# A change to a kernel

A Trainium2 kernel in raw Bass. Each change is traced through the code before it is run; then its result is given, and at the end why.

## The inputs

From the reference program:

~~~python
D_MODEL = 1024
BATCH = 1
SEQ = 256
DEPTH = 2
DEC_BATCH = 8
DEC_SEQ = 8
PAST_LEN = 1024
PAGE_SIZE = 128
H_A = 6
H_B = 6
H_C = 4
N_HEADS_TOT = H_A + H_B + H_C
D_HEAD = D_MODEL // N_HEADS_TOT
D_MIX = N_HEADS_TOT * D_HEAD
D_C = D_HEAD // 2
H_IDX = 8
D_IDX = D_HEAD
TOPK_MAX = 256
DIL_CFG = ((128, 1), (512, 4), (2048, 16))
A_WIN = 2048
N_BUCKETS = 32
MAX_DIST = 128
D_FF = 4 * D_MODEL
Q_BLOCK = 128
DN_ALPHA = (2 * DEPTH) ** 0.25
DN_BETA = (8 * DEPTH) ** -0.25
LN_EPS = 1e-5
PROJ_SIZES = (H_A * D_HEAD, H_A * D_HEAD, H_A * D_HEAD,
              H_B * D_HEAD, H_B * D_HEAD, H_B * D_HEAD,
              H_IDX * D_IDX, D_IDX, H_IDX,
              H_C * 2 * D_C, H_C * 2 * D_C, H_C * 2 * D_C)
N_IN = sum(PROJ_SIZES)
kernel_name = 'hybrid_dilated_dsa_diff_decoder'
~~~

The reference program's inputs, by name, type and shape:

~~~text
x_prompt: float32 [1, 256, 1024]
x_sample: float32 [8, 8, 1024]
cache_a_k: float32 [2, 8, 1024, 6, 64]
cache_a_v: float32 [2, 8, 1024, 6, 64]
cache_b_k: float32 [2, 80, 128, 6, 64]
cache_b_v: float32 [2, 80, 128, 6, 64]
cache_b_ik: float32 [2, 80, 128, 64]
cache_c_k: float32 [2, 80, 128, 4, 2, 32]
cache_c_v: float32 [2, 80, 128, 4, 64]
page_table: int32 [8, 8]
c_prompt: float32 [1, 1024]
c_sample: float32 [8, 1024]
rel_bias: float32 [32, 16]
w_ada_mix: float32 [2, 1024, 3072]
b_ada_mix: float32 [2, 3072]
w_in: float32 [2, 1024, 3656]
lam: float32 [2, 4, 32]
subln_g: float32 [2, 64]
w_o: float32 [2, 1024, 1024]
ln1_g: float32 [2, 1024]
ln1_b: float32 [2, 1024]
w_ada_mlp: float32 [2, 1024, 3072]
b_ada_mlp: float32 [2, 3072]
w_up: float32 [2, 1024, 4096]
w_down: float32 [2, 4096, 1024]
ln2_g: float32 [2, 1024]
ln2_b: float32 [2, 1024]
~~~

## The kernel

This version passes the check below. Parts that the changes do not touch are left out, as marked.

~~~python
import math
from contextlib import ExitStack
import numpy as np
import concourse.bass as bass
from concourse import mybir
F32 = mybir.dt.float32
BF16 = mybir.dt.bfloat16
I32 = mybir.dt.int32
ALU = mybir.AluOpType
ACT = mybir.ActivationFunctionType
AX_X = mybir.AxisListType.X
ds = bass.ds
P = 128
D = 1024
KD = D // P
DEPTH = 2
TP = 256
NB = 8
NT = 8
TS = NB * NT
T = TP + TS
PAST = 1024
L = PAST + NT
PAGE = 128
NPG = PAST // PAGE
N_PHYS = 80
HA = HB = 6
HC = 4
HI = 8
H = HA + HB + HC
DH = 64
DC = 32
FF = 4096
NCOND = 1 + NB
TOPK_P = min(256, TP // 4)
TOPK_S = min(256, L // 4)
ALPHA = (2 * DEPTH) ** 0.25
EPS = 1e-5
FAR = -1e30
TAKEN = -3e38
LAM_INIT = [0.8 - 0.6 * math.exp(-0.3 * l) for l in range(DEPTH)]
QI, QA, QB, QC, KA, KB, KC, KI, WI = 0, 4, 7, 10, 12, 15, 18, 20, 21
NZ = 22
VA, VB, VC = 0, 384, 768
ADA_T, V_T, FEAT_T, WO_T, UP_T, DOWN_T = 24, 8, 20, 8, 32, 32
RING = 4
V_AT = ADA_T
FEAT_AT = V_AT + V_T
ADA2_AT = FEAT_AT + FEAT_T
WO_AT = ADA2_AT + ADA_T
UP_AT = WO_AT + WO_T
DOWN_AT = UP_AT + UP_T
TILES = DOWN_AT + DOWN_T
AT = {"mix": 0, "v": V_AT, "feat": FEAT_AT, "mlp": ADA2_AT, "wo": WO_AT, "up": UP_AT, "down": DOWN_AT}
def some(kind, l, first, last):
    return [(kind, l, i) for i in range(first, last)]
def weave(dense, ada):
    out, taken = [], 0
    for n, d in enumerate(dense):
        upto = len(ada) // 2 * (n + 1) // len(dense) * 2
        out += [d, *ada[taken:upto]]
        taken = upto
    return out
INDEXED = [QI + i for i in range(4)]
FEATS = [QA, QA + 1, QA + 2, KA, KA + 1, KA + 2, QC, KC]
LATE = [QC + 1, KC + 1, QB, QB + 1, QB + 2, KB, KB + 1, KB + 2]
MADE = INDEXED + [KI, WI] + FEATS + LATE
MADE_AT = {m: n for n, m in enumerate(MADE)}
BESIDE = [(some("mix", 0, 16, ADA_T) if l == 0 else []) + some("mlp", l, 0, 16) for l in range(DEPTH)]
GAP = [some("mlp", l, 16, 20) for l in range(DEPTH)]
def mlp_tiles(l):
    dense = some("up", l, 0, UP_T) + some("down", l, 0, DOWN_T)
    mix = some("mix", l + 1, 0, ADA_T) if l + 1 < DEPTH else []
    return dense[:4] + weave(dense[4:8], some("mlp", l, 20, ADA_T)) + weave(dense[8:60], mix) + dense[60:]
def proj_tiles(l):
    dense = [("feat", l, m) for m in FEATS] + some("v", l, 0, V_T)
    return dense[:1] + weave(dense[1:13], BESIDE[l]) + dense[13:]
START = [2, 1]
DOTS = [{6: 2, 7: 2, 8: 3, 9: 3, 10: 3, 11: 3}, {5: 2, 6: 2, 7: 2, 8: 2, 9: 2, 10: 3, 11: 3}]
def dots_behind(l, n):
    upto = [sum(c for m, c in DOTS[l].items() if m < x) for x in (n, n + 1)]
    return range(*upto)
FIRST = some("mix", 0, 0, 16)
INDEX = [[("feat", l, m) for m in INDEXED] for l in range(DEPTH)]
PROJ = [proj_tiles(l) for l in range(DEPTH)]
MID = [[("feat", l, m) for m in LATE] for l in range(DEPTH)]
MIXOUT = [some("wo", l, 0, WO_T) for l in range(DEPTH)]
MLP = [mlp_tiles(l) for l in range(DEPTH)]
STREAM = FIRST + [t for l in range(DEPTH) for t in (*INDEX[l], *PROJ[l], *MID[l], *MIXOUT[l], *GAP[l], *MLP[l])]
PLACE = {t: n for n, t in enumerate(STREAM)}
DIST0 = L - 1
NDIST = DIST0 + P
REP = 16
G = 32
RC = 2 * G
A_W = NPG * HA * DH
ROW = 1024
K_AT, CK_AT, CV_AT, V_AT_ = 0, NPG * 384, NPG * 512, NPG * 640
SLOT = NPG * ROW
CHECKED = "every page number was checked where the indexer's keys of the first layer were loaded"
UNITS = 2 * NB
ITEMS = 16
PAGES = NPG * 16
PAIRS = NB // 2
P_ADA, P_LN, P_SUB, P_NLAM, P_COEF = 0, 48, 80, 81, 82
NPAR = 83
AT_O = [0, 1, 2, 4, 5, 6, 3, 7]
class Signal:
    def __init__(self, sem, per, depth=0, each=1):
        self.sem, self.per, self.each, self.spare = sem, per, each, depth * each
    def done(self, l, n):
        return (l * self.per + n + 1) * self.each + self.spare
    def free(self, l, n):
        return (l * self.per + n + 1) * self.each
class Unit:
    def __init__(self, n):
        self.n, self.b, self.s, self.second = n, n % NB, n % 2, n >= NB
        self.q, self.k, self.qc, self.kc = (QB, KB, QC + 1, KC + 1) if self.second else (QA, KA, QC, KC)
        self.v, self.vc = (VB, VC + P) if self.second else (VA, VC)
        self.o = 4 if self.second else 0
SLOTS = [*([n] for n in range(13)), [13, 14], [15], [ITEMS]]
def item(n):
    qt, g = n % 2, (6, 0, 1, 2, 7, 3, 4, 5)[n // 2]
    return qt, g, (P if qt == 0 else TP), (2 if g < 6 else 4)
def repeat(ap, n):
    return bass.AP(ap.tensor, ap.offset, [*[list(x) for x in ap.ap], [0, n]])
def program(nc, a, out):
    ctx = ExitStack()
    with ctx:
        def sb(name, shape, dt=F32):
            return ctx.enter_context(nc.sbuf_tensor(name, shape, dt))
        def sem(name):
            return ctx.enter_context(nc.semaphore(name))
# ... lines 134 to 160 left out
        S = sb("S", [P, 2, L])
        znew = sb("znew", [P, 2 * (TS - NT) + NT])
        ptbuf = sb("ptbuf", [P, 9 * P])
        PT = ptbuf[:, :].rearrange("p (j r) -> p j r", j=9)
# ... lines 165 to 210 left out
        dist_s = nc.dram_tensor("dist_sample", [H, REP, NDIST], F32, kind="Internal").ap()
        psf = ctx.enter_context(nc.psum_tensor("psf", [P, 8 * 512], F32))
# ... lines 213 to 304 left out
        N_FIRST = 16 * len(first)
        N_CONST = 16 * len(consts)
        N_DIST = 16 * (HA + HB + 2 * HC + P // REP)
        UNIT = [Unit(n) for n in range(UNITS)]
        def used(t):
            return PLACE[t] + 1
        def in_bank(m):
            return bank[(2, 5, 6, 7)[m]]
        def late_bank(i):
            return bank[5 if i else 3]
        def gn_bank(c):
            return bank[(4, 2)[c]]
        def v_bank(g, tt):
            return (0, 1, 5, 6)[2 * g + tt]
        def up_bank(m):
            return bank[(5, 6, 0, 1)[m] if m < 4 else 6 + m % 2]
        def wo_bank(m):
            return bank[(5, 6, 0, 1)[m % 4]]
        def mean_bank(j):
            return bank[(2, 0)[j]]
        def square_bank(j):
            return bank[(7, 1)[j]]
        def ada_group(t):
            kind, l, i = t
            return 12 * l + (6 if kind == "mlp" else 0) + i // 4
        def loaded(l, u):
            i = u.n // 2
            return (128 + 4 * PAGES) * l + (128 + PAGES * (i - 3) if u.second else 32 * (i + 1))
        @block.sync
        def _(sp):
            def load(t):
                kind, l, i = t
                n = PLACE[t]
                if n >= RING:
                    sp.wait_ge(tile_used, n - RING + 1)
                sp.dma_start(ring[:, n % RING].rearrange("p k m -> p (k m)"),
                             a["tiles"][l * TILES + AT[kind] + i]).then_inc(ld_w[n % RING], 16)
            def copy_cache(l, n):
                b, p0 = n // 4, 32 * (n % 4)
                sp.dma_start(out["cache_a"][l * NB + b, p0:p0 + 32, :],
                             a["cache_a"][l * NB + b, p0:p0 + 32, :]).then_inc(st_a, 16)
            def pages(b, why=None):
                sp.sem_inc(passed, 1)
                _, at = nc.values_load_multi_w_load_instructions(ptab[0:1, ds(b * NPG, NPG)], [mybir.EngineType.SP],
                                                                 min_val=0, max_val=N_PHYS - 1,
                                                                 skip_runtime_bounds_check_because=why)
                return at
            def load_pages(l, at, pool, w0, dst, signal):
                for j in range(NPG):
                    sp.dma_start(dst[:, j, :], pool[ds(at[j] + l * N_PHYS, 1), :, w0:w0 + dst.shape[2]]
                                 .rearrange("o p w -> (o p) w")).then_inc(signal, 16)
            def load_ik(l, b):
                load_pages(l, pages(b), a["pool_ik"], 0, ik[b], ld_ik[b])
            def load_a(l, u, half, *fours):
                for e in fours:
                    n, at = A_W // 2, (K_AT, V_AT_)[half]
                    sp.dma_start(kv[:, u.s, at + n * e:at + n * e + n],
                                 a["cache_a"][l * NB + u.b, :, half * A_W + n * e:half * A_W + n * e + n]
                                 ).then_inc((ld_k, ld_v)[half][u.s], 16)
            def load_b(l, u, at, half):
                load_pages(l, at, a["pool_bv" if half else "pool_bk"], 0, (k_in, v_in)[half][u.s], (ld_k, ld_v)[half][u.s])
            def load_c(l, u, at, half):
                load_pages(l, at, a["pool_cv" if half else "pool_ck"], P * u.second, (ck_in, cv_in)[half][u.s],
                           (ld_ck, ld_cv)[half][u.s])
# ... lines 369 to 392 left out
            for l in range(DEPTH):
# ... lines 394 to 406 left out
                for t in PROJ[l]:
                    load(t)
                    if t[0] == "mix" or t[0] == "mlp":
                        if l == 0 and d > 3 and biases < N_DIST // 16:
                            sp.wait_ge(st_dist, 16)
                            load_bias(biases)
                            load_bias(biases + 1)
                            biases += 2
                        continue
                    if l == 0 and d < 2:
                        load_ik(l, d + 2)
                    if d in (2, 3):
                        if l == 0 and d == 2:
                            sp.wait_ge(st_dist, 16)
                        load_a(l, UNIT[0], 0, d - 2)
# ... lines 422 to 440 left out
                def load_keys(u, at):
                    if u.second:
                        load_b(l, u, at, 0)
                    else:
                        load_a(l, u, 0, 0, 1)
                        load_c(l, u, at, 0)
# ... lines 447 to 449 left out
                for u in UNIT[:-2]:
                    then, after = UNIT[u.n + 2], UNIT[u.n + 3] if u.n + 3 < UNITS else None
                    at, was = pages(after.b, CHECKED) if after else None, at
                    if after:
                        sp.wait_ge(u_s.sem, u_s.done(l, u.n + 1))
                        load_keys(after, at)
                    if u.n + RING - 1 < len(MID[l]):
                        load(MID[l][u.n + RING - 1])
                    sp.wait_ge(u_o.sem, u_o.done(l, u.n))
# ... lines 459 to 469 left out
                for t in MLP[l]:
                    load(t)
                    if t[0] == "up" or t[0] == "down":
                        if d == 4:
                            sp.wait_ge(v_set.sem, v_set.done(l, 7))
# ... lines 475 to 477 left out
                        if d == 8:
                            sp.wait_ge(z_set.sem, z_set.done(l, NZ - 1))
                            sp.dma_start(out["z"][l], zT[:, KA:KI + 1, :]).then_inc(st_state, 16)
                        if d % 2 == 1 and d > 3:
                            copy_cache(l, d // 2 - 2)
                        if l + 1 < DEPTH and 8 <= d < 24 and d % 2 == 0:
                            load_ik(l + 1, d // 2 - 4)
                        d += 1
# ... lines 486 to 503 left out
            def modulate_sample(scale, add, k):
                hs = hT[:, k, TP:T].rearrange("p (b t) -> p b t", t=NT)
                pool.tensor_tensor(hs, xT[:, k, TP:T].rearrange("p (b t) -> p b t", t=NT),
                                   repeat(scale[:, k, 1:NCOND], NT), ALU.mult)
                pool.drain()
                pool.tensor_tensor(hs, hs, repeat(add[:, k, 1:NCOND], NT), ALU.add).then_inc(h_sample.sem, 1)
# ... lines 510 to 547 left out
        def _(act):
# ... lines 549 to 556 left out
            def ada_out(t):
                n = ada_group(t)
                act.wait_ge(tile_used, used(t))
                if n:
                    act.wait_ge(ada_tp, n)
                act.activation(adarow[:], bank[3], ACT.Copy).then_inc(ada_row, 1)
# ... lines 563 to 568 left out
            def pages(b, why=None):
                act.sem_inc(passed, 1)
                _, at = nc.values_load_multi_w_load_instructions(ptab[0:1, ds(b * NPG, NPG)],
                                                                 [mybir.EngineType.Activation], min_val=0, max_val=N_PHYS - 1,
                                                                 skip_runtime_bounds_check_because=why)
                return at
            def load_ik(b):
                at = pages(b)
                for j in range(NPG):
                    act.dma_start(ik[b][:, j, :], a["pool_ik"][ds(at[j], 1)].rearrange("o p w -> (o p) w")
                                  ).then_inc(ld_ik[b], 16)
# ... lines 580 to 583 left out
            for l in range(DEPTH):
                if l:
                    act.wait_ge(st_state, 48 * l)
                def feature(m, ps):
                    act.wait_ge(tile_used, used(("feat", l, m)))
                    act.activation(zT[:, m, :], ps[:, 0:T], ACT.Copy, scale=zscale[:, m:m + 1]).then_inc(z_set.sem, 1)
# ... lines 590 to 598 left out
                def dots(n):
                    w = P if n < HI else TP
                    act.wait_ge(pd_ps.sem, pd_ps.done(l, n))
                    act.wait_ge(pd_acc.sem, pd_acc.free(l, n))
                    act.activation(S[:, n % 4 // 2, 256 * (n % 2):256 * (n % 2) + w], bank[5 + n % 2][:, 0:w], ACT.Relu
                                   ).then_inc(pd_relu.sem, 1)
                def sample_dots(i):
                    act.wait_ge(sd_ps.sem, sd_ps.done(l, i))
                    act.wait_ge(sc_ps.sem, sc_ps.free(l, i))
                    act.activation(S[:, i % 2, 0:PAST], psf[:, 5 * 512:5 * 512 + PAST], ACT.Relu).then_inc(sd_relu.sem, 1)
                def beside(n):
                    d = n - START[l]
                    if 0 <= d < PAIRS:
                        sample_dots(d)
                    if d == 0:
                        act.wait_ge(sn_ps.sem, sn_ps.done(l, 0))
                        act.activation(rnew[:], bank[7][:, 128:128 + PAIRS * NT], ACT.Relu).then_inc(sn_relu.sem, 1)
                    if n == min(DOTS[l]):
                        act.wait_ge(sc_ps.sem, sc_ps.done(l, PAIRS - 1))
                    for k in dots_behind(l, n):
                        dots(k)
                def exp_unit(u):
                    act.wait_ge(u_logit.sem, u_logit.done(l, u.n))
                    act.activation(znew[:, TS - NT:TS], S[:, 0, PAST:L], ACT.Exp, bias=nmx[:, u.s, 0:1],
                                   accum_out=sm[:, u.s, 1:2])
                    act.activation(S[:, 0, 0:PAST], S[:, 0, 0:PAST], ACT.Exp, bias=nmx[:, u.s, 0:1],
                                   accum_out=sm[:, u.s, 0:1]).then_inc(u_exp.sem, 1)
                n = 0
                for t in PROJ[l]:
                    kind, _, i = t
                    if kind == "mix" or kind == "mlp":
                        if i % 4 == 3:
                            ada_out(t)
# ... lines 632 to 634 left out
                    beside(n)
                    if l == 0 and n == 0:
                        load_ik(7)
                    if kind == "v" and i == V_T - 2:
                        exp_unit(UNIT[0])
                    if kind == "v" and i % 4 == 3:
                        g = i // 4
                        act.wait_ge(tile_used, used(t))
# ... lines 643 to 647 left out
                    n += 1
                feature(LATE[0], late_bank(0))
                def load_c_keys(u, at):
                    for j in range(NPG):
                        act.dma_start(ck_in[u.s][:, j, :],
                                      a["pool_ck"][ds(at[j] + l * N_PHYS, 1), :, P:2 * P].rearrange("o p w -> (o p) w")
                                      ).then_inc(ld_ck[u.s], 16)
                def turned_unit(u):
                    act.wait_ge(u_tp.sem, u_tp.done(l, u.n))
                    act.wait_ge(u_o.sem, u_o.free(l, u.n))
                    act.activation(PT[0:TS, NPG, :], bank[2][0:TS, 256:384], ACT.Copy).then_inc(u_nset.sem, 1)
                    for e in range(2):
                        ins = act.activation(ptbuf[:, 512 * e:512 * e + 512], bank[3 + e], ACT.Copy)
                    ins.then_inc(u_tset.sem, 1)
                def exp_item(n):
                    qt, g, w, maps = item(n)
                    act.wait_ge(i_logit.sem, i_logit.done(l, n))
                    for m in range(maps):
                        v = S[:, 1, w * m:w * m + w]
                        ins = act.activation(v, v, ACT.Exp, bias=nmxi[:, m:m + 1], accum_out=smi[:, m:m + 1])
                    ins.then_inc(i_exp.sem, 1)
                def turned_item(n):
                    qt, g, w, maps = item(n)
                    act.wait_ge(i_tp.sem, i_tp.done(l, n))
                    act.wait_ge(i_o.sem, i_o.free(l, n))
                    act.activation(PTi[:, 0:2 * w], bank[7][:, 0:2 * w], ACT.Copy).then_inc(i_tset.sem, 1)
                def root(c):
                    act.wait_ge(gn_ps.sem, gn_ps.done(l, c))
                    act.activation(sq[:, c, :], gn_bank(c)[:, 0:T], ACT.Sqrt, bias=epsc[:]).then_inc(gn_std.sem, 1)
                for u in UNIT:
                    slots = SLOTS[u.n]
                    turned_unit(u)
                    if slots[0]:
                        turned_item(slots[0] - 1)
                    if u.n + 1 < UNITS:
                        exp_unit(UNIT[u.n + 1])
                    if slots[0] < ITEMS:
                        exp_item(slots[0])
                    if NB <= u.n + 3 < UNITS:
                        at = pages(UNIT[u.n + 3].b, CHECKED)
                        load_c_keys(UNIT[u.n + 3], at)
                    for k in slots[1:]:
                        turned_item(k - 1)
                        exp_item(k)
                    if u.n + 1 < len(LATE):
                        feature(LATE[u.n + 1], late_bank(u.n + 1))
                root(0)
                root(1)
                def squares(j, k):
                    act.wait_ge(res_set.sem, res_set.done(l, KD * j + k))
                    act.wait_ge(ln_acc.sem, ln_acc.free(l, (KD - 1) * j + k) if k < KD - 1
                                else ln_acc.done(l, (KD - 1) * j + k - 2))
                    act.activation(sq[:, k % 2, :], xT[:, k, :], ACT.Square).then_inc(ln_sq.sem, 1)
                def norm(j):
# ... lines 702 to 704 left out
                    act.activation(rstd[:], rstd[:], ACT.Sqrt, bias=epsc[:]).then_inc(ln_std.sem, 1)
                    if j == 0 and GAP[l]:
                        ada_out(GAP[l][3])
                    if j == 0 or l + 1 < DEPTH:
                        for k in range(KD):
                            act.wait_ge(ln_n.sem, ln_n.done(l, KD * j + k))
                            act.activation(hT[:, k, 0:TP], xT[:, k, 0:TP], ACT.Identity, scale=gain[:, k, 0:1],
                                           bias=shift[:, k, 0:1]).then_inc(h_prompt.sem, 1)
                    for k in range(KD):
                        if j == 0 or l + 1 < DEPTH:
                            act.wait_ge(h_prompt.sem, h_prompt.done(l + j, KD * (1 - j) + k))
                            act.wait_ge(h_sample.sem, h_sample.done(l + j, KD * (1 - j) + k))
# ... lines 717 to 737 left out
        def _(pe):
            for signal in (u_s, u_tp, u_o, i_tp, i_o, sc_ps):
                pe.sem_inc(signal.sem, signal.spare)
            def slot_of(t):
                n = PLACE[t]
                pe.wait_ge(ld_w[n % RING], 16 * (n // RING) + 16)
                return n % RING
            def wide(s, kk):
                return ring[:, s].rearrange("p (e b) m -> p e (b m)", e=2)[:, kk, :]
            def h_wait(l, j, k):
                pe.wait_ge(h_prompt.sem, h_prompt.done(l, KD * j + k))
                pe.wait_ge(h_sample.sem, h_sample.done(l, KD * j + k))
            def chunk(t, ps, rhs):
                s = slot_of(t)
                for k in range(KD):
                    ins = pe.matmul(ps[:, 0:T], ring[:, s, k, :], rhs[:, k, :], start=k == 0, stop=k == KD - 1)
                ins.then_inc(tile_used, 1)
            def four_by_chunks(l, j, tiles, to):
                slots = [slot_of(t) for t in tiles]
                for k in range(KD):
                    h_wait(l, j, k)
                    for m in range(4):
                        ins = pe.matmul(to(m)[:, 0:T], ring[:, slots[m], k, :], hT[:, k, :], start=k == 0,
                                        stop=k == KD - 1)
                        if k == KD - 1:
                            ins.then_inc(tile_used, 1)
            def ada_tile(t):
                n, i = ada_group(t), t[2] % 4
                if i == 0 and n:
                    pe.wait_ge(ada_row, n)
                s = slot_of(t)
                for kk in range(2):
                    c = 2 * i + kk
                    g = c % 4
                    ins = pe.matmul(bank[3][G * g:G * g + G, :], cz[:, c, :], wide(s, kk), start=c < 4, stop=c >= 4)
                ins.then_inc(tile_used, 1)
                return n if i == 3 else None
            def ada_turn(n):
                pe.wait_ge(ada_row, n + 1)
                if n:
                    pe.wait_ge(ada_set, n)
                for q in range(4):
                    ins = pe.matmul(bank[4][:, G * q:G * q + G], adarow[:, P * q:P * q + P], sumG[:], start=True,
                                    stop=True)
                ins.then_inc(ada_tp, 1)
            def sums(l, j):
                pe.wait_ge(ln_acc.sem, ln_acc.done(l, (KD - 1) * (j + 1) - 1))
                pe.matmul(mean_bank(j)[:, 0:T], onesd[:], acc[:, 0, :], start=True, stop=False)
                pe.matmul(square_bank(j)[:, 0:T], onesd[:], acc[:, 1, :], start=True, stop=False)
                pe.wait_ge(res_set.sem, res_set.done(l, KD * j + KD - 1))
                pe.matmul(mean_bank(j)[:, 0:T], onesd[:], xT[:, KD - 1, :], start=False, stop=True)
                pe.wait_ge(ln_sq.sem, ln_sq.done(l, KD * j + KD - 1))
                pe.matmul(square_bank(j)[:, 0:T], onesd[:], sq[:, (KD - 1) % 2, :], start=False, stop=True
                          ).then_inc(ln_mm.sem, 1)
            pe.wait_ge(silu_done, 1)
            for n, t in enumerate(FIRST):
                ada_tile(t)
                if n == 3:
# ... lines 796 to 799 left out
                    pe.wait_ge(sum_set, 1)
                if n >= 4 and n % 4 == 0:
                    ada_turn(n // 4 - 1)
            ada_turn(3)
            pe.wait_ge(zeroed, 2)
            for l in range(DEPTH):
# ... lines 806 to 812 left out
                def prompt_dots(n):
                    qt, h = n // HI, n % HI
                    w = P if qt == 0 else TP
                    q = slice(64 * (h % 2), 64 * (h % 2) + 64)
                    pe.wait_ge(pd_relu.sem, pd_relu.free(l, n))
                    pe.matmul(bank[5 + n % 2][:, 0:w], zT[q, QI + h // 2, P * qt:P * qt + P], zT[q, KI, 0:w],
                              start=True, stop=True).then_inc(pd_ps.sem, 1)
                def pair_dots(i):
                    for b in (2 * i, 2 * i + 1):
                        pe.wait_ge(ld_ik[b], PAGES * l + PAGES)
                    pe.wait_ge(sd_relu.sem, sd_relu.free(l, i))
                    for q in range(2):
                        for s in range(2):
                            pe.matmul(bank[5 + q][64 * s:64 * s + 64, :], qi[:, i, s, :],
                                      ik[2 * i + s][:, 4 * q:4 * q + 4, :], start=True, stop=True)
                    pe.drain()
                    pe.sem_inc(sd_ps.sem, 1)
                def pair_sums(i):
                    pe.wait_ge(sd_relu.sem, sd_relu.done(l, i))
                    for q in range(2):
                        pe.matmul(bank[2][64 * q:64 * q + 64, :], wall[:, i, :], S[:, i % 2, 512 * q:512 * q + 512],
                                  start=i == 0, stop=i == PAIRS - 1)
                    pe.matmul(bank[7][0:TS, 256:256 + NT], wall[:, i, :], rnew[:, NT * i:NT * i + NT],
                              start=i == 0, stop=i == PAIRS - 1)
                    pe.drain()
                    pe.sem_inc(sc_ps.sem, 1)
                def beside(n):
# ... lines 840 to 867 left out
                    if d == PAIRS:
                        pe.sem_inc(sc_sum.sem, 1)
                    if n == min(DOTS[l]):
                        pe.wait_ge(sd_relu.sem, sd_relu.done(l, PAIRS - 1))
                    for k in dots_behind(l, n):
                        prompt_dots(k)
                def keys_wait(u):
                    pe.wait_ge(ld_k[u.s], loaded(l, u))
                    pe.wait_ge(ld_ck[u.s], PAGES * (NB * l + u.n // 2 + 1))
                def values_wait(u):
                    pe.wait_ge(ld_v[u.s], loaded(l, u))
                    pe.wait_ge(ld_cv[u.s], PAGES * (NB * l + u.n // 2 + 1))
                def logits(u):
# ... lines 881 to 887 left out
                    for q in range(3):
                        w = 512 if q < 2 else NT
                        if q == 2 and u.n:
                            pe.wait_ge(u_nset.sem, u_nset.done(l, u.n - 1))
                        for c in range(4):
# ... lines 893 to 895 left out
                            else:
                                rhs = zT[:, u.k + c if c < 3 else u.kc, t0:t0 + NT]
                            masked = u.second and c < 3
                            ins = pe.matmul(psf[G * c:G * c + G, 512 * q:512 * q + w], qs[:, u.s, G * c:G * c + G], rhs,
                                            start=True, stop=not masked)
                            if q == 2 and not masked:
                                ins.then_inc(u_s.sem, 1)
                        if u.second:
# ... lines 904 to 908 left out
                def turn(u):
# ... lines 910 to 918 left out
                    else:
                        pe.wait_ge(z_set.sem, z_set.done(l, MADE_AT[LATE[0]]))
                    pe.sem_inc(passed, 1)
                    for j in range(NPG // 2):
# ... lines 923 to 938 left out
                def turn_out(u):
                    pe.wait_ge(u_oset.sem, u_oset.done(l, u.n))
                    pe.matmul(bank[3][:, P:P + 64], osb[:], turnO[:], start=True, stop=True).then_inc(u_ot.sem, 1)
                def item_logits(n):
                    qt, g, w, maps = item(n)
                    pe.wait_ge(i_logit.sem, i_logit.free(l, n))
                    if n < len(LATE):
                        pe.wait_ge(z_set.sem, z_set.done(l, MADE_AT[LATE[n]]))
                    for m in range(maps):
                        if m == 2:
# ... lines 949 to 954 left out
                        topk = 3 <= g < 6
                        if topk and m == 0:
                            pe.wait_ge(psel_set.sem, psel_set.done(l, 0))
                        ins = pe.matmul(dst, zT[q, cq, P * qt:P * qt + P], zT[q, ck, 0:w], start=True, stop=not topk)
                        if topk:
                            ins = pe.matmul(dst, ident16[:], psel[:, psel_at[qt]:psel_at[qt] + w], start=False, stop=True)
                        if m >= maps - 2:
                            ins.then_inc(i_s.sem, 1)
                def item_turn(n):
                    qt, g, w, maps = item(n)
                    pe.wait_ge(i_p.sem, i_p.done(l, n))
                    pe.wait_ge(i_out.sem, i_out.free(l, n))
                    for kt in range(w // P):
                        for e in range(2):
                            own = (e,) if g < 6 else (2 * e, 2 * e + 1)
                            for m in own:
                                ins = pe.matmul(bank[7][:, 2 * P * kt + P * e:2 * P * kt + P * e + P],
                                                S[:, 1, w * m + P * kt:w * m + P * kt + P], dg[:, m, :],
                                                start=m == own[0], stop=m == own[-1])
                    ins.then_inc(i_tp.sem, 1)
                def item_outputs(n):
                    qt, g, w, maps = item(n)
                    pe.wait_ge(i_tset.sem, i_tset.done(l, n))
                    for kt in range(w // P):
                        ins = pe.matmul(bank[7][:, 0:2 * P], vp[:, kt, P * g:P * g + P],
                                        PTi[:, 2 * P * kt:2 * P * kt + 2 * P], start=kt == 0, stop=kt == w // P - 1)
                    ins.then_inc(i_o.sem, 1)
                def mix_out(m, *ks):
                    s = slot_of(MIXOUT[l][m])
                    for k in ks:
                        ins = pe.matmul(wo_bank(m)[:, 0:T], ring[:, s, k, :], oT[:, AT_O[k], :], start=k == 0, stop=k == KD - 1)
                    return ins
                def head_sums(c):
                    pe.wait_ge(gn_sq.sem, gn_sq.done(l, c))
                    pe.matmul(gn_bank(c)[:, 0:T], oneshd[:], sq[:, c, :], start=True, stop=True).then_inc(gn_ps.sem, 1)
                turned, made = None, 0
                for t in PROJ[l]:
                    kind, _, i = t
                    if kind == "mix" or kind == "mlp":
                        n = ada_tile(t)
                        turned = n if n is not None else turned
                        continue
                    if kind == "feat":
# ... lines 998 to 1002 left out
                    else:
# ... lines 1004 to 1011 left out
                        for kk in range(2):
                            first, last = s + kk == 0, s == 3 and kk == 1
                            for h in range(2):
                                pe.matmul(bank[7][TS * h:TS * h + TS, 0:256], hT[:, 2 * s + kk, TP:T],
# ... lines 1016 to 1021 left out
                    made += 1
                    if turned is not None:
                        ada_turn(turned)
                        turned = None
                    if kind == "v" and i == V_T - 2:
                        logits(UNIT[0])
                chunk(MID[l][0], late_bank(0), hT)
                for u in UNIT[:-1]:
                    slots = SLOTS[u.n]
                    turn(u)
                    logits(UNIT[u.n + 1])
                    if slots[0]:
                        item_turn(slots[0] - 1)
                    item_logits(slots[0])
                    values(u)
                    if slots[0]:
                        item_outputs(slots[0] - 1)
                    if u.n + 1 < len(LATE):
                        pe.wait_ge(i_logit.sem, i_logit.done(l, slots[0]))
                        chunk(MID[l][u.n + 1], late_bank(u.n + 1), hT)
                    for k in slots[1:]:
                        item_turn(k - 1)
                        item_logits(k)
                    turn_out(u)
                    for k in slots[1:]:
                        item_outputs(k - 1)
                u = UNIT[-1]
# ... lines 1049 to 1079 left out
                for t in MLP[l][4:]:
# ... lines 1081 to 1084 left out
                    elif kind == "down":
                        m, q = i // 4, i % 4
                        if i == 0:
                            pe.wait_ge(up_set.sem, up_set.done(l, FF // P - 1))
                        if q == 0 and m >= 2:
                            pe.wait_ge(res_set.sem, res_set.done(l, KD + m - 2))
                        s = slot_of(t)
                        for k in range(KD):
                            ins = pe.matmul(bank[6 + m % 2][:, 0:T], ring[:, s, k, :], uT[:, KD * q + k, :],
                                            start=q + k == 0, stop=q == 3 and k == KD - 1)
                        ins.then_inc(tile_used, 1)
                    else:
                        n = ada_tile(t)
                        turned = n if n is not None else turned
                        continue
                    if turned is not None:
                        ada_turn(turned)
                        turned = None
                if turned is not None:
                    ada_turn(turned)
                sums(l, 1)
        @block.vector
        def _(dve):
# ... lines 1108 to 1177 left out
            def gains(l, j):
                at = P_LN + 2 * KD * j
                ada = adaT[:, 2 * l + 1, :, :] if j == 0 else adaT[:, 2 * l + 2, :, :]
                dve.tensor_tensor(gain[:], ada[:, KD:2 * KD, :], repeat(par_all[:, l, at:at + KD], NCOND), ALU.mult)
                dve.tensor_tensor(shift[:], ada[:, KD:2 * KD, :], repeat(par_all[:, l, at + KD:at + 2 * KD], NCOND),
                                  ALU.mult)
                dve.drain()
                dve.tensor_tensor(shift[:], shift[:], ada[:, 0:KD, :], ALU.add)
                dve.drain()
            def norm(l, j):
                def less_mean(*ks):
                    for k in ks:
                        dve.tensor_tensor(xT[:, k, :], xT[:, k, :], mean_bank(j)[:, 0:T], ALU.subtract)
                def scaled(*ks):
                    for k in ks:
                        dve.tensor_tensor(xT[:, k, :], xT[:, k, :], rstd[:], ALU.mult).then_inc(ln_n.sem, 1)
# ... lines 1194 to 1209 left out
            def take8():
                dve.max(m8[0:TS, 0, :], work)
                dve.drain()
                dve.match_replace(work, m8[0:TS, 0, :], work, TAKEN)
                dve.drain()
            for l in range(DEPTH):
# ... lines 1216 to 1230 left out
                        own(bank[7][q, 64:128]), own(tmask[q, :]), ALU.mult)
                ins.then_inc(wi_set.sem, 1)
                dve.drain()
                def weigh(n):
                    qt, h = n // HI, n % HI
                    w, at = (P, psel_at[0]) if qt == 0 else (TP, psel_at[1])
                    dve.wait_ge(pd_relu.sem, pd_relu.done(l, n))
                    dve.scalar_tensor_tensor(psc[:, at:at + w], S[:, n % 4 // 2, 256 * (n % 2):256 * (n % 2) + w],
                                             wiq[:, qt, h:h + 1],
                                             cmask[:, TP - w:TP] if h == 0 else psc[:, at:at + w], ALU.mult, ALU.add
                                             ).then_inc(pd_acc.sem, 1)
                    dve.drain()
                blocks = [(psel_at[0], P), (psel_at[1], TP)]
                def prompt_take8():
                    for e, (at, w) in enumerate(blocks):
                        dve.max(m8[:, e, :], psc[:, at:at + w])
                    dve.drain()
                    for e, (at, w) in enumerate(blocks):
                        dve.match_replace(psc[:, at:at + w], m8[:, e, :], psc[:, at:at + w], TAKEN)
                    dve.drain()
                def read_logits(u):
                    dve.wait_ge(u_s.sem, u_s.done(l, u.n))
                    dve.wait_ge(u_tp.sem, u_tp.free(l, u.n))
                    dve.sem_inc(passed, 1)
                    dve.tensor_tensor_reduce(out=S[:, 0, :], in0=psf[:, 0:L], in1=sbias[u.second][:], scale=1.0,
                                             scalar=-3e38, op0=ALU.add, op1=ALU.max, accum_out=mx[:, u.s, 0:1])
                    dve.drain()
                    dve.tensor_scalar(nmx[:, u.s, 0:1], mx[:, u.s, 0:1], -1.0, None, ALU.mult).then_inc(u_logit.sem, 1)
                turned, made, taken = None, 0, 0
                for t in PROJ[l]:
                    kind, _, i = t
                    if kind == "mix" or kind == "mlp":
                        turned = t if i % 4 == 3 else turned
                        continue
                    if made == START[l] + PAIRS:
                        dve.wait_ge(sc_sum.sem, sc_sum.done(l, 0))
                        for q in range(2):
                            dve.tensor_copy(work[:, 512 * q:512 * q + 512], bank[2][64 * q:64 * q + 64, :])
                        dve.tensor_tensor(work[:, PAST:L], bank[7][0:TS, 256:256 + NT], smask[:], ALU.add
                                          ).then_inc(sc_copied.sem, 1)
                        dve.drain()
                    for k in dots_behind(l, made):
                        weigh(k)
                    if turned is not None:
                        ada_add(turned)
                        turned = None
                    if kind == "v" and i == V_T - 2:
                        if l == 0:
                            dve.wait_ge(ld_dist, N_DIST)
                        read_logits(UNIT[0])
                    while taken < (made - START[l] - PAIRS) * 2:
                        take8()
                        taken += 1
                    made += 1
                def read_outputs(u):
                    dve.wait_ge(u_o.sem, u_o.done(l, u.n))
                    dve.tensor_tensor(rs[:, u.s, 0:1], sm[:, u.s, 0:1], sm[:, u.s, 1:2], ALU.add)
                    dve.drain()
                    dve.reciprocal(rs[:, u.s, 0:1], rs[:, u.s, 0:1])
                    dve.drain()
                    dve.tensor_scalar(osb[:], bank[3][:, 0:P], rs[:, u.s, 0:1], par_all[:, l, P_COEF:P_COEF + 1],
                                      ALU.mult, ALU.mult).then_inc(u_oset.sem, 1)
                def place_outputs(u):
                    dve.wait_ge(u_ot.sem, u_ot.done(l, u.n))
                    t0 = TP + NT * u.b
                    for half in range(2):
                        q = slice(64 * half, 64 * half + 64)
                        first = bank[3][q, P + NT * half:P + NT * half + NT]
                        ins = dve.tensor_copy(oT[q, u.o:u.o + 4, t0:t0 + NT],
                                              bass.AP(first.tensor, first.offset, [list(first.ap[0]), [2 * NT, 4], [1, NT]]))
                    ins.then_inc(u_out.sem, 1)
                def item_read(n):
                    qt, g, w, maps = item(n)
                    dve.wait_ge(i_s.sem, i_s.done(l, n))
                    dve.wait_ge(i_tp.sem, i_tp.free(l, n))
                    dve.sem_inc(passed, 1)
                    for m in range(maps):
                        head = 2 * g + m if g < 6 else HA + HB + 2 * (g - 6) + m // 2
                        dve.tensor_tensor_reduce(out=S[:, 1, w * m:w * m + w],
                                                 in0=bank[5 + m % 2][:, w * (m // 2):w * (m // 2) + w],
                                                 in1=pbias[:, head, TP - w:TP], scale=1.0, scalar=-3e38, op0=ALU.add,
                                                 op1=ALU.max, accum_out=mxi[:, m:m + 1])
                    dve.drain()
                    dve.tensor_scalar(nmxi[:, 0:maps], mxi[:, 0:maps], -1.0, None, ALU.mult).then_inc(i_logit.sem, 1)
                def item_scale(n):
                    qt, g, w, maps = item(n)
                    dve.wait_ge(i_exp.sem, i_exp.done(l, n))
                    dve.reciprocal(rsi[:, 0:maps], smi[:, 0:maps])
                    dve.drain()
                    for m in range(maps):
                        if g >= 6 and m % 2:
                            ins = dve.tensor_scalar(dg[:, m, :], ident[:], rsi[:, m:m + 1], par_all[:, l, P_NLAM:P_NLAM + 1],
                                                    ALU.mult, ALU.mult)
                        else:
                            ins = dve.tensor_scalar(dg[:, m, :], ident[:], rsi[:, m:m + 1], None, ALU.mult)
                    ins.then_inc(i_p.sem, 1)
                def item_out(n):
                    qt, g, w, maps = item(n)
                    dve.wait_ge(i_o.sem, i_o.done(l, n))
                    for e in range(2):
                        q = slice(64 * e, 64 * e + 64)
                        ins = dve.tensor_copy(oT[q, AT_O[g], P * qt:P * qt + P], bank[7][q, P * e:P * e + P])
                    ins.then_inc(i_out.sem, 1)
                def head_squares(c):
                    o = oT[:, 3 + 4 * c, :]
                    dve.tensor_tensor(sq[:, c, :], o, o, ALU.mult).then_inc(gn_sq.sem, 1)
                def head_norm(c):
                    o = oT[:, 3 + 4 * c, :]
                    dve.wait_ge(gn_std.sem, gn_std.done(l, c))
                    dve.reciprocal(sq[:, c, :], sq[:, c, :])
                    dve.drain()
                    dve.scalar_tensor_tensor(o, o, par_all[:, l, P_SUB:P_SUB + 1], sq[:, c, :], ALU.mult, ALU.mult
                                             ).then_inc(gn_set.sem, 1)
                early = taken
                for u in UNIT[:-1]:
                    n, slots = u.n, SLOTS[u.n]
                    read_logits(UNIT[n + 1])
                    item_read(slots[0])
                    read_outputs(u)
                    item_scale(slots[0])
                    if slots[0]:
                        item_out(slots[0] - 1)
                    for k in slots[1:]:
                        item_read(k)
                    upto = min(TOPK_S // 8, early + (TOPK_S // 8 - early) * (n + 1) // (NB - 1))
                    while taken < upto - 1:
                        take8()
                        taken += 1
                    place_outputs(u)
                    for k in slots[1:]:
                        item_scale(k)
                        item_out(k - 1)
                    while taken < upto:
                        take8()
                        taken += 1
                    if n == NB - 2:
                        dve.tensor_scalar(sel[0:TS, :], work, TAKEN / 2, FAR, ALU.is_gt, ALU.mult
                                          ).then_inc(sel_set.sem, 1)
                    if 2 <= n < 2 + TOPK_P // 8:
                        prompt_take8()
                    if n == 1 + TOPK_P // 8:
                        dve.tensor_scalar(psel[:], psc[:], TAKEN / 2, FAR, ALU.is_gt, ALU.mult).then_inc(psel_set.sem, 1)
                dve.drain()
                head_squares(0)
                read_outputs(UNIT[-1])
                item_out(ITEMS - 1)
                place_outputs(UNIT[-1])
                dve.drain()
                head_squares(1)
                gains(l, 0)
                head_norm(0)
                head_norm(1)
                if l:
                    dve.wait_ge(ln_x.sem, ln_x.done(l - 1, 2 * KD - 1))
                for m in range(KD):
                    dve.wait_ge(tile_used, used(MIXOUT[l][m]))
                    residual(l, 0, m)
                norm(l, 0)
                if GAP[l]:
                    ada_add(GAP[l][3])
                turned = None
                for t in MLP[l]:
                    kind, _, i = t
                    if kind == "up":
                        dve.wait_ge(up_relu.sem, up_relu.done(l, i))
                        dve.tensor_tensor(uT[:, i, :], sq[:, i % 2, :], sq[:, i % 2, :], ALU.mult).then_inc(up_set.sem, 1)
                    elif kind == "down":
                        if i == 3:
                            dve.wait_ge(ln_x.sem, ln_x.done(l, KD - 1))
                        if i == 4 * KD - 1 and l + 1 < DEPTH:
                            gains(l, 1)
                        if i % 4 == 3:
                            dve.wait_ge(tile_used, used(t))
                            residual(l, 1, i // 4)
                    else:
                        turned = t if i % 4 == 3 else turned
                        continue
                    if turned is not None:
                        ada_add(turned)
                        turned = None
                if turned is not None:
                    ada_add(turned)
                norm(l, 1)
def bucket(dist):
    exact, n_buckets, far = 16, 32, 128
    n = max(dist, 0)
    if n < exact:
        return n
    return min(exact + int(math.log(n / exact) / math.log(far / exact) * (n_buckets - exact)), n_buckets - 1)
def constants():
    dist = DIST0 - np.arange(NDIST)
    onehot = np.zeros((34, NDIST), np.float32)
    onehot[[bucket(d) for d in dist], np.arange(NDIST)] = 1
    held = np.zeros(NDIST)
    for win, dil in ((128, 1), (512, 4), (2048, 16)):
        held += (dist >= 0) & (dist <= win) & (dist % dil == 0)
    onehot[32] = np.where(held > 0, np.log(np.maximum(held, 1)), FAR)
    onehot[33] = np.where(dist >= 0, 0, FAR)
    relrows = np.zeros((2, H), np.float32)
    relrows[0, :HA] = 1
    relrows[1, HA:] = 1
    zscale = np.ones((P, NZ), np.float32)
    zscale[:, QI:QC] = DH ** -0.5
    zscale[:, QC:KA] = DC ** -0.5
    hd = np.arange(P) // DH
    ht = np.arange(2 * HI * NT)
    bt = np.arange(TS)
    selB = np.zeros((TS, NB, G), np.float32)
    for b in range(NB):
        for r in range(2 * NT):
            selB[b * NT + r % NT, b, r] = 1
    sumC = np.zeros((RC, 32), np.float32)
    for r in range(RC):
        sumC[r, r // 16 * NT + r % NT] = 1
    is1 = ((np.arange(P) // NT) % 2 == 1).astype(np.float32)
    p, j = np.arange(P)[:, None], np.arange(TP)[None]
    t, u = np.arange(TS)[:, None] % NT, np.arange(NT)[None]
    f, bf = np.float32, mybir.dt.np(BF16)
    return {
        "ident": np.eye(P, dtype=f), "ident16": np.eye(P).astype(bf),
        "onesd": np.full((P, P), 1 / D, f), "oneshd": ((hd[:, None] == hd[None]) / DH).astype(f),
        "zscale": zscale, "relrows": relrows, "onehot": onehot,
        "rep": (np.arange(HI)[:, None] == ht[None] // NT % HI).astype(f),
        "tmask": (ht[:, None] % NT == bt[None] % NT).astype(f),
        "selB": selB.astype(bf), "sumC": sumC, "ismap1": np.stack([is1, 1 - is1], 1),
        "cmask": np.where(P + p - j >= 0, 0, FAR).astype(f), "smask": np.where(t >= u, 0, FAR).astype(f),
    }
def kernel(**inputs):
    import concourse.bacc as bacc
    from concourse.bass_utils import run_bass_kernel_spmd
    v = {k: np.asarray(x) for k, x in inputs.items()}
    def narrow(w):
        return w.reshape(-1, KD, P, w.shape[1] // P, P).transpose(3, 0, 2, 1, 4).reshape(-1, P, KD * P)
    def wide(w):
        return w.reshape(4, 2, P, w.shape[1] // 512, 512).transpose(3, 0, 2, 1, 4).reshape(-1, P, KD * P)
    names = ("qa", "ka", "va", "qb", "kb", "vb", "qi", "ki", "wi", "qc", "kc", "vc")
    sizes = (384, 384, 384, 384, 384, 384, 512, 64, 8, 256, 256, 256)
    at = dict(zip(names, np.cumsum((0,) + sizes[:-1])))
    tiles, wki = [], []
    for l in range(DEPTH):
        part = {n: v["w_in"][l][:, at[n]:at[n] + s] for n, s in zip(names, sizes)}
        tiles += [wide(v["w_ada_mix"][l]),
                  wide(np.concatenate([part[n] for n in ("va", "vb", "vc")], 1)),
                  narrow(np.concatenate([part[n] for n in ("qi", "qa", "qb", "qc", "ka", "kb", "kc")], 1)),
                  wide(v["w_ada_mlp"][l]), narrow(v["w_o"][l]), narrow(v["w_up"][l]), narrow(v["w_down"][l])]
        w = np.concatenate([part["ki"], part["ki"], part["wi"]], 1)
        wki.append(w.reshape(KD, P, -1).transpose(1, 0, 2))
    def turned(k):
        n, _, f = k.shape
        return k.transpose(0, 2, 1).reshape(n, f // P, P, PAGE).transpose(0, 2, 1, 3).reshape(n, P, f)
    n_pool = DEPTH * N_PHYS
    ca = np.stack([turned(v["cache_a_k"].reshape(-1, P, 384)), v["cache_a_v"].reshape(-1, P, 384)])
    ki = v["cache_b_ik"].reshape(n_pool, P, DH).transpose(0, 2, 1)
    chunk = lambda x: x.reshape(x.shape[:-1] + (-1, P))
    cols = lambda x: np.moveaxis(chunk(x), -1, 0)
    params = np.concatenate([
        cols(v["b_ada_mix"]), cols(v["b_ada_mlp"]), cols(v["ln1_g"]), cols(v["ln1_b"]), cols(v["ln2_g"]),
        cols(v["ln2_b"]), np.tile(v["subln_g"], (1, 2)).T[:, :, None]], 2)
# ... lines 1489 to 1504 left out
    for name, x in arrays.items():
        x = np.ascontiguousarray(x)
        feeds[f"in_{name}"] = x
        ins[name] = nc.dram_tensor(f"in_{name}", x.shape, mybir.dt.from_np(x.dtype), kind="ExternalInput").ap()
    outs = {n: nc.dram_tensor(f"out_{n}", s, F32, kind="ExternalOutput").ap() for n, s in shapes.items()}
# ... lines 1510 to 1531 left out
~~~

## The check

Each version is built for the chip and then run in the instruction-level simulator with its race detector on. The run must end, and the outputs must be finite and agree with the reference within bounds. A version can fail by a data race, a semaphore race, a deadlock, NaN or inf, wrong values, a read of memory that it has not written, or a refusal by the build. The simulator fills memory that was never written with NaN and refuses most reads of bytes that still belong to an earlier tile. The race detector takes semaphore waits and drains, with what follows from them, as order. Queue order serves between TensorE's matmuls and transposes, except in the row-tile case below; on another engine it does not order a compute instruction's write after an earlier compute instruction's read, whatever the distance. It also counts as data races, when nothing orders them, two engines on one PSUM bank and 32-partition quadrant, reads included; two matmuls from different row tiles of one tiling mode into one bank and quadrant; and two Pool instructions in which different Q7 cores both read or both write the same 16 partitions, the cores being counted from each operand's start partition. A wait on an engine's compute instruction covers its earlier compute instructions. Most reads of SBUF or PSUM bytes last written under another tensor's name are refused, padding included.

## Change 1, to the kernel above

~~~diff
--- before.py
+++ after.py
@@ -1348,22 +1348,24 @@
                     item_read(slots[0])
                     read_outputs(u)
                     item_scale(slots[0])
-                    if slots[0]:
+                    if slots[0] and (n + 1 < len(LATE) or slots[1:]):
                         item_out(slots[0] - 1)
                     for k in slots[1:]:
                         item_read(k)
-                    upto = min(TOPK_S // 8, early + (TOPK_S // 8 - early) * (n + 1) // (NB - 1))
+                    upto = min(TOPK_S // 8, early + (TOPK_S // 8 - early) * (n + 1) // (NB - 2))
                     while taken < upto - 1:
                         take8()
                         taken += 1
                     place_outputs(u)
+                    if slots[0] and n + 1 >= len(LATE) and not slots[1:]:
+                        item_out(slots[0] - 1)
                     for k in slots[1:]:
                         item_scale(k)
                         item_out(k - 1)
                     while taken < upto:
                         take8()
                         taken += 1
-                    if n == NB - 2:
+                    if n == NB - 3:
                         dve.tensor_scalar(sel[0:TS, :], work, TAKEN / 2, FAR, ALU.is_gt, ALU.mult
                                           ).then_inc(sel_set.sem, 1)
                     if 2 <= n < 2 + TOPK_P // 8:
~~~

### Trace

1. Hunk by hunk, all in the vector block's unit loop.
 - The early `item_out(slots[0] - 1)` gains `(n + 1 < len(LATE) or slots[1:])`. It touches bank 7, `oT`, `i_o` and `i_out`.
 - `upto` divides by `NB - 2` instead of `NB - 1`. It touches `work` and `m8`.
 - A second `item_out` follows `place_outputs(u)` under the complementary condition.
 - `sel` is written at `n == NB - 3` instead of `NB - 2`. It touches `work`, `sel` and `sel_set`.

2. Which trips move? `len(LATE)` is 8, and `SLOTS` is `[n]` for 0 to 12, `[13, 14]` for 13 and `[15]` for 14. At n=0 `slots[0]` is 0, so neither call runs. At n=1 to 6 the early call stays. At n=7 to 12 and 14 the late call runs. At n=13 `slots[1:]` is `[14]`, so the early call stays. Each item leaves once and in order: 0 to 5, 6 to 11, 12, then 13 by `item_out(k - 1)`, 14 at n=14, and 15 after the loop. The `i_out` counts are unchanged.

3. Can `place_outputs(u)` now wait on something that needs the postponed `item_out`? It waits for `u_ot`, raised by `turn_out(u)`. At n=7 the PE order is `turn(7)`, `logits(8)`, `item_turn(6)`, `item_logits(7)`, `values(7)`, `item_outputs(6)`, then `turn_out(7)`; `n + 1 < 8` is false, so no chunk runs. `item_turn(6)` waits on `i_out.free(l, 6)`, met by `item_out(5)` in trip 6. `turn_out(7)` waits on `u_oset`, from `read_outputs(7)`, still earlier on DVE. The postponed `item_out(6)` is wanted first by `item_turn(7)` in PE trip 8, after `turn_out(7)`. No cycle.

4. Trip 13 is the dangerous one. PE runs `item_turn(13)` before `turn_out(13)`, and it needs `item_out(12)`. Had that call moved behind `place_outputs(13)`, a cycle would close. The `slots[1:]` test keeps it early. At n=14 PE has one slot: `item_outputs(14)` precedes `turn_out(14)`, and `item_out(14)` runs before the DVE drain that leads into `read_outputs(UNIT[-1])`. An `item_turn(15)` in the omitted tail would find its count coming.

5. Could hidden lines of `turn`, `values` or `item_logits` wait on the moved output? Up to `turn_out(u)`, no such wait existed in a form needing `item_out(slots[0] - 1)` before `item_outputs(slots[0] - 1)`, because that would have been cyclic already. Between `item_outputs` and `turn_out` no lines are hidden for these trips. Closed.

6. Does bank 7 stay intact for the later read? `item_turn(n)` rewrites it after `i_out.free(l, n)`. The depth of `i_out` is declared out of sight. The passing trip 13 has `item_turn(13)` overwriting what `item_out(12)` reads, and `i_p(13)` comes from `item_scale(13)`, issued before that read, so only a depth of one protects it. ACT reads bank 7 in `turned_item(n)` after `i_tp`, behind that same wait. The Trainium skill's PSUM page counts collisions by bank and quadrant; logits use banks 5 and 6 for items and 0 to 2 for units, values and outputs bank 3. No overlap.

7. `oT` writes: `item_out` covers columns below 256 and `place_outputs` columns from 256, so the swap creates no overlap. Could a reader rely on `u_out` for item 14? Item 14 is g=5, slot 6, whose sample columns also need unit 15, whose placement follows `item_out(14)`. `head_squares(0)` reads slot 3, items 0 and 1, behind a drain.

8. Top-k count: `TOPK_S` is 256, so 32 rounds. The last projection trip has `made` 15, giving `early` 18 for layer 0 and 20 for layer 1. Layer 0: n=0 gives 18+14//6=20, n=3 gives 27, n=5 gives 32. Layer 1: n=0 gives 22, n=5 gives 32. At n=6 and after, `min` holds it at 32. So `sel` at n=5 follows exactly 32 rounds, and `take8` ends with a drain.

9. Is `sel` overwritten too early? Its readers are masked logits, from unit 8, issued in PE trip 7. For layer 1, the preceding layer's last masked logits were finished before `read_outputs(UNIT[-1])` passed `u_o`. `sel_set` still rises once per layer. The declaration of `sel` is omitted. `psc`, `S` and `PT` are all live at n=6 as well, so sharing with them is already excluded. `psel` at n=9 is untouched.

10. The riskiest new access is the late bank-7 read of `item_out(14)` and its kin, closed by `pe.wait_ge(i_out.sem, i_out.free(l, n))` in `item_turn`. The deadlock risk at trip 13 is closed by the `slots[1:]` condition. No fault is found; the small residue lies in undeclared placement of `sel`. The forecast is a pass.

Verdict before the run: it passes the check (chance of passing: 93 in 100).

### Result

The version passed the check. It also gave the right result on a Trainium2 chip.

## Why change 1 passed

A near version deadlocked:

~~~text
DeadlockException: Deadlock detected!
simulate(): machine quiescent with 22 timeline(s) still parked — deadlock:
  Core 0: PE waits for DVE, DVE waits for PE.
  Core 0: PE is stuck at I-11207 (Matmult, kernel.py:971): i_out (Sem181) is 13 and must be >= 14. DVE I-15732 (TensorCopy, kernel.py:1332) would add 1, but comes 10 instructions after I-15722, where DVE is stuck; 19 more instructions would add to it.
  Core 0: DVE is stuck at I-15722 (EventSemaphore, just before kernel.py:1309): i_s (Sem174) is 28 and must be >= 30. PE I-11214 (Matmult, kernel.py:960) would add 1, but comes 6 instructions after I-11207, where PE is stuck; 35 more instructions would add to it.
[cut]
~~~

From that version to this one:

~~~diff
--- before.py
+++ after.py
@@ -1349,5 +1349,5 @@
                     read_outputs(u)
                     item_scale(slots[0])
-                    if slots[0] and n + 1 < len(LATE):
+                    if slots[0] and (n + 1 < len(LATE) or slots[1:]):
                         item_out(slots[0] - 1)
                     for k in slots[1:]:
@@ -1358,5 +1358,5 @@
                         taken += 1
                     place_outputs(u)
-                    if slots[0] and n + 1 >= len(LATE):
+                    if slots[0] and n + 1 >= len(LATE) and not slots[1:]:
                         item_out(slots[0] - 1)
                     for k in slots[1:]:
~~~

The easiest place to break is trip 13, the only one in the DVE loop with two slots, `[13, 14]`. There PE issues `item_turn(13)` before `item_logits(14)`, and `item_turn(13)` has `pe.wait_ge(i_out.sem, i_out.free(l, n))` ahead of its matmuls, which needs `item_out(12)`. DVE runs `item_read(k)` for `k` = 14 before `place_outputs(u)`, and that read waits for `item_logits(14)`. So `item_out(12)` must stay ahead of `item_read(14)`. The test `(n + 1 < len(LATE) or slots[1:])` keeps it there, and `not slots[1:]` stops a second call.

The near version lacked both parts. Its message fits layer 0. `i_out` must be >= 14, which is `free(0, 13)`; it stands at 13, likely the 12 outputs of items 0 to 11 plus one spare. `i_s` must be >= 30, which is item 14 at two increments each, and stands at 28 after items 0 to 13. The missing TensorCopy is 10 instructions past the stuck DVE wait.

In trips 7 to 12 and 14 there is one slot, so no `item_read` stands between, and PE issues `item_outputs` before `turn_out` without needing the postponed copy. The top-k rounds still reach 32 at n=5, before `sel` is written. The deciding rule, that each queue blocks in order on a wait nobody ahead can meet, comes from the code and the message.

The trace in hindsight. The forecast was right. Step 4 decided it: "Had that call moved behind place_outputs(13), a cycle would close", kept off by `slots[1:]`. Step 4 argued through `turn_out(13)`; the near version met the cycle sooner, at `item_read(14)`, which the step did not name. Step 6 left the depth of `i_out` open. The message's 13 after 12 outputs points to a spare of one, which is what that step required. Step 9 left the declaration of `sel` open; the pass settles that no fault the check can see arises from writing it one trip earlier. Steps 4 and 10 touch the omitted tail for item 15, and step 5 reasons about hidden lines of `turn`, `values` and `item_logits`; the pass agrees with both.

To carry over. When a release such as `item_out` is moved later in a software-pipelined loop, trace the trip with an extra slot separately, and check every wait it now stands behind, here `item_read(k)` as well as `place_outputs(u)`, against what the other queue must first obtain from that release.
